# SSD intra-chunk decay weights: dt folded into the exponent bias, two masked exponentials per head, clamped and summed

A Trainium2 kernel in Tile, reviewed for correctness before it was run.

## The reference

~~~python
import math
import jax, jax.numpy as jnp
from jax import lax
import numpy as np
D_MODEL = 1024
BATCH = 1
SEQ = 512
DEPTH = 2
N_EVEN = (DEPTH + 1) // 2
N_ODD = DEPTH // 2
EPS = 1e-6
MLA_HEADS = 16
QK_NOPE = 64
QK_ROPE = 32
V_DIM = 64
Q_LORA = 384
KV_LORA = 256
MLA_W = MLA_HEADS * V_DIM
ROPE_THETA = 10000.0
Q_BLOCK = 128
CONV_W = 1024
CONV_K = 31
SSD_HEAD_DIM = 64
SSD_HEADS = 24
SSD_W = SSD_HEADS * SSD_HEAD_DIM
SSD_GROUPS = 4
SSD_HPG = SSD_HEADS // SSD_GROUPS
SSD_STATE = 128
SSD_CONV_K = 5
SSD_CHUNK = 128
XBC_W = SSD_W + 2 * SSD_GROUPS * SSD_STATE
SC_W = 512
SC_K = 3
E_IN = Q_LORA + KV_LORA + QK_ROPE + MLA_W + 3 * CONV_W
O_IN = SSD_W + XBC_W + 2 * SSD_HEADS + 4 * SC_W
kernel_name = "hybrid_mla_conformer_ssd_shortconv_encoder"
def _offsets(*widths):
    out, acc = [], 0
    for w in widths[:-1]:
        acc += w
        out.append(acc)
    return out
def rms_norm(x, g):
    xf = x.astype(jnp.float32)
    y = xf * lax.rsqrt(jnp.mean(xf * xf, axis=-1, keepdims=True) + EPS)
    return (y * g.astype(jnp.float32)).astype(x.dtype)
def layer_norm(x, g, b):
    xf = x.astype(jnp.float32)
    xc = xf - jnp.mean(xf, axis=-1, keepdims=True)
    var = jnp.mean(xc * xc, axis=-1, keepdims=True)
    return (xc * lax.rsqrt(var + EPS) * g.astype(jnp.float32) + b.astype(jnp.float32)).astype(x.dtype)
def dw_conv(u, w):
    k = w.shape[0]
    return lax.conv_general_dilated(
        u, w[:, None, :].astype(u.dtype), window_strides=(1,), padding=[(k // 2, k // 2)],
        dimension_numbers=("NWC", "WIO", "NWC"), feature_group_count=u.shape[-1])
def rope_tables(seq):
    half = QK_ROPE // 2
    inv = ROPE_THETA ** (-jnp.arange(half, dtype=jnp.float32) / half)
    ang = jnp.arange(seq, dtype=jnp.float32)[:, None] * inv[None, :]
    return jnp.cos(ang), jnp.sin(ang)
def apply_rope(x, cos, sin):
    x1, x2 = jnp.split(x, 2, axis=-1)
    cos = cos.astype(x.dtype)
    sin = sin.astype(x.dtype)
    return jnp.concatenate([x1 * cos - x2 * sin, x2 * cos + x1 * sin], axis=-1)
def mla(q_c, kv_c, k_r, w_uq, q_g, w_ukv, kv_g, cos, sin):
    b, s, _ = q_c.shape
    q = (rms_norm(q_c, q_g) @ w_uq).reshape(b, s, MLA_HEADS, QK_NOPE + QK_ROPE)
    q_nope = q[..., :QK_NOPE]
    q_rope = apply_rope(q[..., QK_NOPE:], cos[None, :, None, :], sin[None, :, None, :])
    kv = (rms_norm(kv_c, kv_g) @ w_ukv).reshape(b, s, MLA_HEADS, QK_NOPE + V_DIM)
    k_nope, v = kv[..., :QK_NOPE], kv[..., QK_NOPE:]
    k_rope = apply_rope(k_r, cos[None], sin[None])
    scale = (QK_NOPE + QK_ROPE) ** -0.5
    nb = s // Q_BLOCK
    def to_blocks(t):
        return jnp.moveaxis(t.reshape(b, nb, Q_BLOCK, *t.shape[2:]), 1, 0)
    def attend(blk):
        qn, qr = blk
        sc = jnp.einsum("bqhd,bkhd->bhqk", qn, k_nope) + jnp.einsum("bqhr,bkr->bhqk", qr, k_rope)
        p = jax.nn.softmax(sc.astype(jnp.float32) * scale, axis=-1).astype(v.dtype)
        return jnp.einsum("bhqk,bkhv->bqhv", p, v)
    o = lax.map(attend, (to_blocks(q_nope), to_blocks(q_rope)))
    return jnp.moveaxis(o, 0, 1).reshape(b, s, MLA_W)
def conformer_conv(a, g, w, bias, ln_g, ln_b):
    u = a * jax.nn.sigmoid(g)
    u = dw_conv(u, w) + bias.astype(u.dtype)
    return jax.nn.silu(layer_norm(u, ln_g, ln_b))
def ssd_scan(xs, dt, a, bm, cm):
    b, s, g, r, p = xs.shape
    l = SSD_CHUNK
    c = s // l
    X = (xs * dt[..., None].astype(xs.dtype)).reshape(b, c, l, g, r, p)
    Bc = bm.reshape(b, c, l, g, -1)
    Cc = cm.reshape(b, c, l, g, -1)
    dA = (dt.astype(jnp.float32) * a.astype(jnp.float32)).reshape(b, c, l, g, r)
    a_cs = jnp.cumsum(jnp.moveaxis(dA, 2, -1), axis=-1)
    tri = jnp.tril(jnp.ones((l, l), dtype=bool))
    L = jnp.exp(jnp.where(tri, a_cs[..., :, None] - a_cs[..., None, :], -jnp.inf))
    cb = jnp.einsum("bclgn,bcsgn->bcgls", Cc, Bc)
    M = (cb[:, :, :, None].astype(jnp.float32) * L).astype(X.dtype)
    y_diag = jnp.einsum("bcgrls,bcsgrp->bclgrp", M, X)
    decay_states = jnp.exp(a_cs[..., -1:] - a_cs).astype(X.dtype)
    states = jnp.einsum("bclgn,bcgrl,bclgrp->bcgrpn", Bc, decay_states, X)
    chunk_cs = jnp.cumsum(jnp.pad(a_cs[..., -1], ((0, 0), (1, 0), (0, 0), (0, 0))), axis=1)
    ctri = jnp.tril(jnp.ones((c + 1, c + 1), dtype=bool))[None, :, :, None, None]
    decay_chunk = jnp.exp(jnp.where(ctri, chunk_cs[:, :, None] - chunk_cs[:, None, :], -jnp.inf)).astype(X.dtype)
    states = jnp.pad(states, ((0, 0), (1, 0), (0, 0), (0, 0), (0, 0), (0, 0)))
    entering = jnp.einsum("bzcgr,bcgrpn->bzgrpn", decay_chunk, states)[:, :-1]
    y_off = jnp.einsum("bclgn,bcgrpn,bcgrl->bclgrp", Cc, entering, jnp.exp(a_cs).astype(X.dtype))
    return (y_diag + y_off).reshape(b, s, g, r, p)
def ssd_mixer(z, xbc, dt_f_raw, dt_b_raw, conv_w, conv_b, dt_bias_f, dt_bias_b,
              a_log_f, a_log_b, d_skip, norm_g):
    b, s, _ = xbc.shape
    gn = SSD_GROUPS * SSD_STATE
    xbc = jax.nn.silu(dw_conv(xbc, conv_w) + conv_b.astype(xbc.dtype))
    xs = xbc[..., :SSD_W].reshape(b, s, SSD_GROUPS, SSD_HPG, SSD_HEAD_DIM)
    bm = xbc[..., SSD_W:SSD_W + gn].reshape(b, s, SSD_GROUPS, SSD_STATE)
    cm = xbc[..., SSD_W + gn:].reshape(b, s, SSD_GROUPS, SSD_STATE)
    dt_f = jax.nn.softplus(dt_f_raw + dt_bias_f).reshape(b, s, SSD_GROUPS, SSD_HPG)
    dt_b = jax.nn.softplus(dt_b_raw + dt_bias_b).reshape(b, s, SSD_GROUPS, SSD_HPG)
    a_f = -jnp.exp(a_log_f).reshape(SSD_GROUPS, SSD_HPG)
    a_b = -jnp.exp(a_log_b).reshape(SSD_GROUPS, SSD_HPG)
    flip = lambda t: jnp.flip(t, axis=1)
    y_fwd = ssd_scan(xs, dt_f, a_f, bm, cm)
    y_bwd = flip(ssd_scan(flip(xs), flip(dt_b), a_b, flip(bm), flip(cm)))
    y = y_fwd + y_bwd + d_skip.reshape(SSD_GROUPS, SSD_HPG, 1).astype(xs.dtype) * xs
    y = y.reshape(b, s, SSD_W) * jax.nn.silu(z)
    gw = SSD_W // SSD_GROUPS
    y = rms_norm(y.reshape(b, s, SSD_GROUPS, gw), norm_g.reshape(SSD_GROUPS, gw))
    return y.reshape(b, s, SSD_W)
def short_conv(g_b, g_c, h, w):
    return g_b * dw_conv(g_c * h, w)
def even_layer(x, norm_g, w_in, w_uq, q_g, w_ukv, kv_g, conv_w, conv_b, ln_g, ln_b, w_out, cos, sin):
    u = rms_norm(x, norm_g) @ w_in
    q_c, kv_c, k_r, z_b, glu_a, glu_g, z_a = jnp.split(
        u, _offsets(Q_LORA, KV_LORA, QK_ROPE, MLA_W, CONV_W, CONV_W, CONV_W), axis=-1)
    o_b = mla(q_c, kv_c, k_r, w_uq, q_g, w_ukv, kv_g, cos, sin) * jax.nn.silu(z_b)
    o_a = conformer_conv(glu_a, glu_g, conv_w, conv_b, ln_g, ln_b) * jax.nn.silu(z_a)
    return x + (jnp.concatenate([o_b, o_a], axis=-1) @ w_out).astype(x.dtype)
def odd_layer(x, norm_g, w_in, conv_c_w, conv_c_b, dt_bias_f, dt_bias_b, a_log_f, a_log_b,
              d_skip, ssd_g, conv_d_w, w_out):
    u = rms_norm(x, norm_g) @ w_in
    z_c, xbc, dt_f, dt_b, g_b, g_c, h_d, z_d = jnp.split(
        u, _offsets(SSD_W, XBC_W, SSD_HEADS, SSD_HEADS, SC_W, SC_W, SC_W, SC_W), axis=-1)
    o_c = ssd_mixer(z_c, xbc, dt_f, dt_b, conv_c_w, conv_c_b, dt_bias_f, dt_bias_b,
                    a_log_f, a_log_b, d_skip, ssd_g)
    o_d = short_conv(g_b, g_c, h_d, conv_d_w) * jax.nn.silu(z_d)
    return x + (jnp.concatenate([o_c, o_d], axis=-1) @ w_out).astype(x.dtype)
def setup_inputs(seed: int = 0) -> dict:
    key = jax.random.key(seed)
    ks = iter(jax.random.split(key, 32))
    nrm = lambda shape, scale: jax.random.normal(next(ks), shape, jnp.float32) * scale
    gain = lambda shape: 1.0 + 0.05 * jax.random.normal(next(ks), shape, jnp.float32)
    NE, NO = N_EVEN, N_ODD
    def dt_bias(shape):
        dt = jnp.exp(jax.random.uniform(next(ks), shape, jnp.float32,
                                        minval=math.log(1e-3), maxval=math.log(1e-1)))
        return dt + jnp.log(-jnp.expm1(-dt))
    def a_log(shape):
        return jnp.log(jax.random.uniform(next(ks), shape, jnp.float32, minval=1.0, maxval=16.0))
    return {
        "x": nrm((BATCH, SEQ, D_MODEL), 1.0),
        "norm_e": gain((NE, D_MODEL)),
        "w_in_e": nrm((NE, D_MODEL, E_IN), D_MODEL ** -0.5),
        "w_uq": nrm((NE, Q_LORA, MLA_HEADS * (QK_NOPE + QK_ROPE)), Q_LORA ** -0.5),
        "q_norm": gain((NE, Q_LORA)),
        "w_ukv": nrm((NE, KV_LORA, MLA_HEADS * (QK_NOPE + V_DIM)), KV_LORA ** -0.5),
        "kv_norm": gain((NE, KV_LORA)),
        "conv_a_w": nrm((NE, CONV_K, CONV_W), CONV_K ** -0.5),
        "conv_a_b": nrm((NE, CONV_W), 0.02),
        "ln_a_g": gain((NE, CONV_W)),
        "ln_a_b": nrm((NE, CONV_W), 0.02),
        "w_out_e": nrm((NE, MLA_W + CONV_W, D_MODEL), (MLA_W + CONV_W) ** -0.5),
        "norm_o": gain((NO, D_MODEL)),
        "w_in_o": nrm((NO, D_MODEL, O_IN), D_MODEL ** -0.5),
        "conv_c_w": nrm((NO, SSD_CONV_K, XBC_W), SSD_CONV_K ** -0.5),
        "conv_c_b": nrm((NO, XBC_W), 0.02),
        "dt_bias_f": dt_bias((NO, SSD_HEADS)),
        "dt_bias_b": dt_bias((NO, SSD_HEADS)),
        "a_log_f": a_log((NO, SSD_HEADS)),
        "a_log_b": a_log((NO, SSD_HEADS)),
        "d_skip": gain((NO, SSD_HEADS)),
        "ssd_norm": gain((NO, SSD_W)),
        "conv_d_w": nrm((NO, SC_K, SC_W), SC_K ** -0.5),
        "w_out_o": nrm((NO, SSD_W + SC_W, D_MODEL), (SSD_W + SC_W) ** -0.5),
        "final_norm": gain((D_MODEL,)),
    }
def reference(x, norm_e, w_in_e, w_uq, q_norm, w_ukv, kv_norm, conv_a_w, conv_a_b, ln_a_g, ln_a_b,
              w_out_e, norm_o, w_in_o, conv_c_w, conv_c_b, dt_bias_f, dt_bias_b, a_log_f, a_log_b,
              d_skip, ssd_norm, conv_d_w, w_out_o, final_norm):
    cos, sin = rope_tables(x.shape[1])
    for i in range(DEPTH):
        j = i // 2
        if i % 2 == 0:
            x = even_layer(x, norm_e[j], w_in_e[j], w_uq[j], q_norm[j], w_ukv[j], kv_norm[j],
                           conv_a_w[j], conv_a_b[j], ln_a_g[j], ln_a_b[j], w_out_e[j], cos, sin)
        else:
            x = odd_layer(x, norm_o[j], w_in_o[j], conv_c_w[j], conv_c_b[j], dt_bias_f[j], dt_bias_b[j],
                          a_log_f[j], a_log_b[j], d_skip[j], ssd_norm[j], conv_d_w[j], w_out_o[j])
    return rms_norm(x, final_norm)
_drawn_inputs = setup_inputs
def setup_inputs(seed=0):
    import zlib
    import numpy as np
    out = dict(_drawn_inputs(seed))
    spreads = {}
    factors = {'q_norm': 8.0,
     'kv_norm': 8.0,
     'conv_a_b': 4.955,
     'ln_a_g': 12.315,
     'ln_a_b': 33.08,
     'conv_c_b': 44.442,
     'd_skip': 200.0,
     'norm_o': 2.953,
     'dt_bias_f': 9.47,
     'a_log_f': 14.109,
     'a_log_b': 3.463,
     'ssd_norm': 31.319}
    for name, (base, spread) in spreads.items():
        noise = np.random.default_rng([zlib.crc32(name.encode()), seed]).standard_normal(out[name].shape)
        drawn = base * np.exp(spread * noise) if base else spread * noise
        out[name] = __import__('jax').numpy.asarray(drawn.astype(out[name].dtype))
    for name, factor in factors.items():
        out[name] = (out[name] * factor).astype(out[name].dtype)
    return out
~~~

## The kernel before

This version passed the check below.

Parts that the change does not touch are left out, as marked.

~~~python
from contextlib import ExitStack
import concourse.bass as bass
import concourse.tile as tile
from concourse import mybir
F32 = mybir.dt.float32
F32R = mybir.dt.float32r
I32 = mybir.dt.int32
BF16 = mybir.dt.bfloat16
AF = mybir.ActivationFunctionType
ALU = mybir.AluOpType
AX = mybir.AxisListType
PSUM = bass.MemoryType.PSUM
P = 128
S = 512
NT = 4
D = 1024
KT = 8
EPS = 1e-6
HEADS = 16
QK = 96
NOPE = 64
ROPE = 32
HD = 64
GRP = 4
HPG = 6
GW = 384
SH = 24
PC = {}
# ... lines 29 to 34 left out
NPC = _o
RC = {}
# ... lines 37 to 40 left out
NRC = _o
KC = {}
# ... lines 43 to 46 left out
NKC = _o
def conv_ranges(k):
    r = []
    for j in range(k):
        d = j - k // 2
        if d == 0:
            continue
        lo, hi = max(0, -d), min(S, S - d)
        r.append((j, slice(lo, hi), slice(lo + d, hi + d)))
    return r
EARLY = ("qkv", "a", "g", "uq", "uv", "uk", "zb", "za")
class Weights:
    def __init__(self, tc, pool, slabs, ahead, raw_bufs, bufs):
        self.tc, self.pool, self.slabs = tc, pool, slabs
        self.ahead, self.raw_bufs, self.bufs = ahead, raw_bufs, bufs
        self.ready, self.i = [], 0
    def _prepare(self):
# ... lines 64 to 67 left out
        raw = self.pool.tile([P, 1152], F32, name="w_raw", tag="w_raw", bufs=self.raw_bufs)[:, :kt * n]
        nc.sync.dma_start(raw, ap)
        hi = self.pool.tile([P, 1152], F32R, name="w_hi", tag="w_hi", bufs=self.bufs)[:, :kt * n]
        lo = self.pool.tile([P, 1152], F32R, name="w_lo", tag="w_lo", bufs=self.bufs)[:, :kt * n]
# ... lines 72 to 78 left out
    def next(self, key):
        self.fetch(self.ahead + 1)
        k, hi, lo = self.ready.pop(0)
        assert k == key, (k, key)
        return hi, lo
OUT_E = (list(range(8)), [4, 5, 6, 7, 0, 1, 2, 3])
# ... lines 85 to 92 left out
def weight_slabs(A):
    out = []
    def block(key, ap, n, step):
        for k0 in range(0, ap.shape[1], step):
            k1 = min(k0 + step, ap.shape[1])
            out.append((key, ap[:, k0:k1, :].rearrange("p k n -> p (k n)"), k1 - k0, n))
    for b in range(2):
# ... lines 100 to 133 left out
ODD_TILES = odd_tiles()
def trunk(ctx, tc, A, out, dbg=None):
    nc = tc.nc
    V, G, SC, T = nc.vector, nc.gpsimd, nc.scalar, nc.tensor
    cp = ctx.enter_context(tc.tile_pool(name="const", bufs=1))
    wp = ctx.enter_context(tc.tile_pool(name="wts", bufs=1))
    wd = ctx.enter_context(tc.tile_pool(name="wide", bufs=1))
    dr = ctx.enter_context(tc.tile_pool(name="dr", bufs=1, space=bass.MemoryType.DRAM))
    bg = ctx.enter_context(tc.tile_pool(name="big", bufs=1))
    layer = ExitStack()
    pg = layer.enter_context(tc.tile_pool(name="even", bufs=1, reuse_waits="tile"))
    ps = ctx.enter_context(tc.tile_pool(name="ps", bufs=1, space=PSUM))
    banks = {"acc": 3, "cv": 1, "sb": 2, "tp": 2}
    npage = {"keep": 16, "att": 21, "keys": 4}
    def page(name, tag, dt=F32):
        return pg.tile([P, S], dt, name=name, tag=tag, bufs=npage[tag])
    def wide(name):
        return wd.tile([P, D], F32, name=name, tag="wide", bufs=4)
    def small(shape, name, bufs=2, dt=F32):
        return cp.tile(shape, dt, name=name, tag=name, bufs=bufs)
    def row(name):
        r = cp.tile([P, D], F32, name="gain", tag="gain", bufs=1)
        nc.sync.dma_start(r, A[name])
        return r
    def bank(tag):
        return ps.tile([P, S], F32, name=tag, tag=tag, bufs=banks[tag])
# ... lines 160 to 162 left out
    ne = cp.tile([P, KT], F32, name="ne")
    nc.sync.dma_start(ne, A["ne"])
    warm = cp.tile([P, 1], F32, name="warm")
    V.memset(warm, 0.0)
    SC.activation(warm, warm, AF.Tanh)
    W = Weights(tc, wp, weight_slabs(A), ahead=1, raw_bufs=2, bufs=3)
    kc = cp.tile([P, NKC], F32, name="kc")
    pc = cp.tile([P, NPC], F32, name="pc")
    rc = cp.tile([P, NRC], F32, name="rc")
# ... lines 172 to 195 left out
    def split_psum(hi, lo, src, gain=None):
# ... lines 197 to 199 left out
        else:
            SC.activation(hi, src, AF.Copy, scale=gain)
            V.scalar_tensor_tensor(lo, src, gain, hi.bitcast(F32), op0=ALU.mult, op1=ALU.subtract)
    def transposed(blocks, tag="tp", rows=P):
# ... lines 204 to 207 left out
    def halves_square(part, x, h):
        j = small([P, S], "junk", bufs=1, dt=BF16)
        SC.activation(j, x[:, h * S:(h + 1) * S], AF.Square, accum_out=part[:, h:h + 1])
        if h == 0:
# ... lines 212 to 222 left out
    def big(name):
        return bg.tile([P, KT, S], F32R, name=name, tag="big", bufs=2)
    def normT(x_tiles, gain, parts, tags):
        hi, lo = big("xT_hi"), big("xT_lo")
        for t in range(NT):
            r, tt = rstd(x_tiles[t], parts[t]), slice(t * P, (t + 1) * P)
            for h in range(2):
                c, hh, kk = page("xn", "keep"), slice(h * S, (h + 1) * S), slice(4 * h, 4 * h + 4)
                V.scalar_tensor_tensor(c, x_tiles[t][:, hh], r, gain[:, hh], op0=ALU.mult, op1=ALU.mult)
                tp = transposed([c[:, k * P:(k + 1) * P] for k in range(4)], tags[t % 2][h])
                split_psum(hi[:, kk, tt], lo[:, kk, tt], tp.rearrange("p (k l) -> p k l", k=4))
# ... lines 234 to 243 left out
    def mm_tm(key, xT, nslabs, n, tags, last=1):
# ... lines 245 to 247 left out
        for s in range(nslabs):
# ... lines 249 to 253 left out
            for t in range(NT):
                if accs[t] is None:
                    accs[t] = bank(tags[t])
                tt = slice(t * P, (t + 1) * P)
                for i, (k1, wh, wl) in enumerate(steps):
                    kk = range(wh.shape[1])
# ... lines 260 to 267 left out
    def gate(dst, z):
        SC.activation(dst, z, AF.Tanh, scale=0.5)
        V.scalar_tensor_tensor(dst, dst, 1.0, z, op0=ALU.add, op1=ALU.mult)
    def split_pages(src, new, pair=None):
# ... lines 272 to 298 left out
    for t in range(NT):
        for h in range(2):
            j = small([P, S], "junk", bufs=1, dt=BF16)
            SC.activation(j, x_t[t][:, h * S:(h + 1) * S], AF.Square, accum_out=ss2[:, t, h:h + 1])
    ms = small([P, 4], "ss")
# ... lines 304 to 307 left out
    for b in range(2):
        for t, a in mm_tm("qkv", xg, 3, 336, four(b)):
            SC.activation(qkv[t][:, b * 336:(b + 1) * 336], a[:, :336], AF.Copy, scale=r4[:, t:t + 1])
    rd = dr.tile([NT, P], F32, name="rd")
    nc.sync.dma_start(rd.rearrange("t q -> q t"), r4)
    rb = page("rb", "att")
    nc.sync.dma_start(rb, rd.rearrange("(o t) q -> o (t q)", o=1).broadcast_to([P, S]))
    xT = [], []
    xh, xl = big("xT_hi"), big("xT_lo")
    for k in range(KT):
        V.scalar_tensor_tensor(xt[k], xt[k], ne[:, k:k + 1], rb, op0=ALU.mult, op1=ALU.mult)
        SC.copy(xh[:, k], xt[k])
        (V if k % 2 else G).tensor_tensor(xl[:, k], xt[k], xh[:, k].bitcast(F32), op=ALU.subtract)
# ... lines 321 to 323 left out
    def rope(dst, src, shape, c, s, name, G=V):
        tmp = pg.tile(shape, F32, name="rope_" + name, tag="rope_" + name, bufs=2)
        ix = (slice(None),) * (len(shape) - 1)
        a, b = ix + (slice(0, 16),), ix + (slice(16, 32),)
        G.tensor_tensor(tmp[a], src[b], s[a], op=ALU.mult)
        G.tensor_tensor(tmp[b], src[a], s[b], op=ALU.mult)
        G.tensor_tensor(dst, src, c, op=ALU.mult)
        G.tensor_tensor(dst, dst, tmp, op=ALU.add)
    kr = pg.tile([P, NT, 96], F32, name="kr")
    G.memset(kr[:, :, :ROPE], 0.0)
    cT = {}
    for nm, o, w in (("q_norm", 0, 384), ("kv_norm", 384, 256)):
        ss = small([P, 4], "ss")
        rs = small([P, 4], "rs")
        for t in range(NT):
            j = small([P, S], "junk", bufs=1, dt=BF16)
            SC.activation(j[:, :w], qkv[t][:, o:o + w], AF.Square, accum_out=ss[:, t:t + 1])
        mean_eps(ss, ss, w)
# ... lines 342 to 355 left out
    cw = pg.tile([P, 8, 31], F32, name="cw")
    G.tensor_scalar(cw.rearrange("p a b -> p (a b)"), pcs("conv_a_w"), 0.5, 0.0, op0=ALU.mult, op1=ALU.add)
    lg = cp.tile([P, 4, 8], F32, name="lg")
# ... lines 359 to 361 left out
    def glu():
        pa, pgt = mm_cm("a", xT), mm_cm("g", xT)
        ut = page("u", "keep")
        SC.activation(ut, pgt, AF.Tanh, scale=0.5)
        V.scalar_tensor_tensor(ut, ut, 1.0, pa, op0=ALU.add, op1=ALU.mult)
        return ut
    SIDE = (14, 16, 13, 17, 12, 18, 11, 19)
    def conv31(ct, ut):
        c, w = bank("cv"), pg.tile([P, D], F32, name="side", tag="side", bufs=1)
        side, t = w[:, :S], w[:, S:]
        wt = lambda j: cw[:, ct, j:j + 1]
        SC.activation(c, ut, AF.Identity, scale=wt(15), bias=pcs("conv_a_b", ct))
        taps = {j: (o, i) for j, o, i in taps31}
        for n, j in enumerate(SIDE):
# ... lines 376 to 384 left out
        cs = pg.tile([P, S], F32, name="cs", tag="cs", bufs=1)
        SC.copy(cs, c)
        G.tensor_tensor(ut, cs, side, op=ALU.add)
    QS = float(QK) ** -0.5
    cb = lambda c: c.rearrange("p t (o i d) -> p t o i d", o=1, i=1).broadcast_to([P, NT, 2, 2, ROPE])
    cosb, sinb = cb(cos), cb(sin)
    keys = [[page("k_t", "keys", F32R) for part in range(2)] for j in range(2)]
    tp = transposed([kr[:, t] for t in range(NT)], "tp", 96)
    for j, r in enumerate((slice(NOPE, 96), slice(0, NOPE))):
        split_psum(*(k[r] for k in keys[j]), tp[r])
    QR, KR = (slice(0, 96), slice(64, 192)), (slice(0, 96), slice(0, 128))
    def up_proj():
        q_tm = pg.tile([P, NT, 2, 192], F32, name="q_tm", tag="m6", bufs=2)
        v_tm = pg.tile([P, NT, 256], F32, name="v_tm", tag="v", bufs=2)
        for t, a in mm_tm("uq", cT["q_norm"], 1, 384, ("acc",) * 4):
            SC.activation(q_tm[:, t].rearrange("p j d -> p (j d)"), a[:, :384], AF.Copy, scale=QS)
            qr = q_tm[:, t, :, NOPE:2 * NOPE].rearrange("p j (i d) -> p j i d", i=2)
            rope(qr, qr, [P, 2, 2, ROPE], cosb[:, t], sinb[:, t], "q")
# ... lines 403 to 405 left out
    def up_keys():
        a = mm_cm("uk", cT["kv_norm"], 2)
        for j, r in enumerate((slice(0, NOPE), slice(NOPE, P))):
            split_psum(*(k[r] for k in keys[j]), a[r])
    def probs(q_tm, n, j, sums):
# ... lines 411 to 416 left out
        for q in range(NT):
            s = bank("sb")
            qs = slice(q * P, (q + 1) * P)
            for n, (l, r) in enumerate(((qh, kh), (qh, kl), (ql, kh))):
                T.matmul(s, l[:, qs], r, start=n == 0, stop=n == 2)
            mx = small([P, 1], "mx", bufs=4)
            V.tensor_reduce(mx, s, axis=AX.X, op=ALU.max, negate=True)
            p = page("p", "att")
            SC.activation(p, s, AF.Exp, bias=mx, accum_out=sums[:, q:q + 1])
            pr.append(p)
        return pr
    sd = dr.tile([8, 2, NT, P], F32, name="sums_d")
# ... lines 429 to 494 left out
    st = [small([P, 2, 6], "bn", bufs=4) for _ in range(NT)]
    for h in range(2):
        for t in range(NT):
            tp = transposed([u[h * 4 + j][:, t * P:(t + 1) * P] for j in range(4)], "tp")
            V.bn_stats(st[t][:, h], tp)
    mv = small([P, NT, 2], "mv", bufs=1)
    rs = small([P, 2, 4], "rs2", bufs=1)
    for t in range(NT):
        V.bn_aggr(mv[:, t], st[t])
    ve = small([P, 4], "ve")
    V.tensor_scalar(ve, mv[:, :, 1], EPS, None, op0=ALU.add)
    rsqrt(rs[:, 0], ve, 4)
    V.tensor_tensor(rs[:, 1], mv[:, :, 0], rs[:, 0], op=ALU.mult)
    ld = dr.tile([2, NT, P], F32, name="ln_d")
    nc.sync.dma_start(ld.rearrange("h t q -> q h t"), rs)
    lb = [page("ln_b", "keys") for _ in range(2)]
    for h in range(2):
        nc.sync.dma_start(lb[h], ld[h].rearrange("(o t) q -> o (t q)", o=1).broadcast_to([P, S]))
    gate_a(6)
    gate_a(7)
    for ct in range(8):
        th, v, y = page("ln_th", "att"), page("ln_v", "att"), u[ct]
        V.tensor_tensor(y, y, lb[0], op=ALU.mult)
        V.tensor_tensor(y, y, lb[1], op=ALU.subtract)
        SC.activation(th, y, AF.Tanh, bias=lg[:, 1, ct:ct + 1], scale=lg[:, 0, ct:ct + 1])
        SC.activation(v, y, AF.Identity, bias=lg[:, 3, ct:ct + 1], scale=lg[:, 2, ct:ct + 1])
        V.scalar_tensor_tensor(v, th, 1.0, v, op0=ALU.add, op1=ALU.mult)
        G.tensor_tensor(oT[8 + ct], oT[8 + ct], v, op=ALU.mult)
    oh, ol = (a + b for a, b in zip(ob, split_pages(oT[8:], None, (big("o_hi"), big("o_lo")))))
    x1 = []
    for t in range(NT):
        x1.append(wide("x1"))
        nc.sync.dma_start(x1[t], A["x"][t * P:(t + 1) * P, :])
    parts = [small([P, 4], "part", bufs=4) for _ in range(NT)]
    for h in range(2):
        c = slice(h * S, (h + 1) * S)
        o = [[p[2 * i + j] for i in OUT_E[h] for j in range(2)] for p in (oh, ol)]
        for t, a in mm_tm("oe", o, 8, 512, four(h), 2 if h else 1):
            V.tensor_tensor(x1[t][:, c], a, x1[t][:, c], op=ALU.add)
            halves_square(parts[t], x1[t], h)
    if dbg == "even":
        for t in range(NT):
            nc.sync.dma_start(out[t * P:(t + 1) * P, :], x1[t])
        layer.close()
        return
    x1d = dr.tile([S, D], F32, name="x1d")
    for t in range(NT):
        nc.sync.dma_start(x1d[t * P:(t + 1) * P, :], x1[t])
    xT = normT(x1, row("norm_o"), parts, (("cv", "acc"), ("acc", "acc")))
    layer.close()
    pg = ctx.enter_context(tc.tile_pool(name="odd", bufs=1, reuse_waits="tile"))
    npage = {"keep": 4}
    def bc(col, n, w):
        return col.rearrange("p (n o) -> p n o", o=1).broadcast_to([P, n, w])
    def over_t(row, n):
        return row.rearrange("p (o n) -> p o n", o=1).broadcast_to([P, NT, n])
    NH = 2 * SH
    def one(shape, name, dt=F32):
        return pg.tile(shape, dt, name=name)
    def tmp(name, tag, bufs, shape=(P, S), dt=F32):
        return pg.tile(list(shape), dt, name=name, tag=tag, bufs=bufs)
    def prow(nm):
        return rc[:, RC[nm][0]:RC[nm][0] + RC[nm][1]]
    zg = [tmp("zg", "zg", GRP, (P, NT, GW)) for _ in range(GRP)]
    dtr = one([P, NT, NH], "dtr")
    taps5, taps3 = conv_ranges(5), conv_ranges(3)
    def conv5(key, i, c):
        z = mm_cm(key, xT)
        w = lambda j: pc[:, PC["conv_c_w"][0] + i * 5 + j:PC["conv_c_w"][0] + i * 5 + j + 1]
        d = tmp("c5t", "c5", 3)
        SC.activation(c, z, AF.Identity, scale=w(2), bias=pcs("conv_c_b", i))
        for j, o, ii in taps5:
            V.scalar_tensor_tensor(c[:, o], z[:, ii], w(j), c[:, o], op0=ALU.mult, op1=ALU.add)
        SC.activation(d, c, AF.Tanh, scale=0.5)
        V.scalar_tensor_tensor(c, d, 1.0, c, op0=ALU.add, op1=ALU.mult)
    oF = [None] * 16
    c4 = lambda t: t.rearrange("p (c l) -> p c l", c=NT)
    inp = [dict() for _ in range(GRP)]
    sc = {}
    def channel_tile(kind, i):
        if kind == "z":
            n = GW if i else GW + NH
            for t, a in mm_tm("z", xT, 3 if i else 4, n, four(1 - i % 2)):
                if not i:
                    V.tensor_tensor(dtr[:, t], a[:, GW:GW + NH], prow("dt_bias"), op=ALU.add)
                gate(zg[i][:, t], a[:, :GW])
        elif kind == "C":
            inp[i]["C"] = tmp("CT", "CT", 2)
            conv5("C", 16 + i, inp[i]["C"])
            inp[i]["x"] = tmp("xs", "xs", 2, (P, NT, GW))
        elif kind == "B":
            bt = tmp("BT", "BT", 1)
            conv5("B", 12 + i, bt)
            tp = transposed([bt[:, t * P:(t + 1) * P] for t in range(NT)], "sb")
            inp[i]["B"], inp[i]["Bt"] = bt, tmp("Bt", "Bt", 1)
            SC.copy(inp[i]["Bt"], tp)
        elif kind == "x":
            c = tmp("c5", "c5", 3)
            conv5("x", i, c)
            tp = transposed([c[:, t * P:(t + 1) * P] for t in range(NT)], "sb")
            g, j = divmod(i, 3)
            SC.copy(inp[g]["x"][:, :, j * P:(j + 1) * P], c4(tp))
        elif kind == "h":
            sc["h"] = tmp("sc_h", "c5", 3)
            SC.copy(sc["h"], mm_cm("h", xT))
        elif kind == "gc":
            z, hp = mm_cm("gc", xT), sc["h"]
            V.tensor_tensor(hp, z, hp, op=ALU.mult)
            c = oF[i] = page("oF", "keep")
            SC.activation(c, hp, AF.Copy, scale=cdw[:, i, 1:2])
            for j, o, ii in taps3:
                V.scalar_tensor_tensor(c[:, o], hp[:, ii], cdw[:, i, j:j + 1], c[:, o], op0=ALU.mult, op1=ALU.add)
        elif kind == "gb":
            z = mm_cm("gb", xT)
            V.tensor_tensor(oF[i], z, oF[i], op=ALU.mult)
        else:
            z = mm_cm("zd", xT)
            gate(sc["h"], z)
            G.tensor_tensor(oF[i], oF[i], sc["h"], op=ALU.mult)
    todo = iter(ODD_TILES)
    def fill(n):
        for _ in range(n):
            kind_i = next(todo, None)
            if kind_i:
                channel_tile(*kind_i)
    fill(2)
    d1, d2, d3, dt = (one([P, NT, NH], n) for n in ("d1", "d2", "d3", "dt"))
    V.scalar_tensor_tensor(d1, dtr, -1.0, dtr, op0=ALU.mult, op1=ALU.min)
    SC.activation(d1, d1, AF.Exp)
    V.tensor_scalar(d2, d1, 2.0, None, op0=ALU.add)
    V.reciprocal(d2, d2)
    V.tensor_tensor(d1, d1, d2, op=ALU.mult)
    V.tensor_tensor(d2, d1, d1, op=ALU.mult)
    V.tensor_scalar(d3, d2, 1.0 / 17, None, op0=ALU.mult)
    for k in (15, 13, 11, 9, 7, 5, 3):
        V.scalar_tensor_tensor(d3, d3, 1.0 / k, d2, op0=ALU.add, op1=ALU.mult)
    V.scalar_tensor_tensor(d3, d3, 1.0, d1, op0=ALU.add, op1=ALU.mult)
    V.tensor_scalar(dtr, dtr, 0.0, None, op0=ALU.max)
    V.scalar_tensor_tensor(dt, d3, 2.0, dtr, op0=ALU.mult, op1=ALU.add)
    aexp = one([P, NH], "aexp")
    SC.activation(aexp, prow("a_log"), AF.Exp)
    V.scalar_tensor_tensor(d1, dt, -1.0, over_t(aexp, NH), op0=ALU.mult, op1=ALU.mult)
    nacs = one([P, NT, NH], "nacs")
    acs = dr.tile([2, SH, S], F32, name="acs")
    back = bank("tp")
    for d in range(2):
        tp = transposed([d1[:, t, d * SH:(d + 1) * SH] for t in range(NT)], "tp", SH)
        cs = tmp("cs", "c5", 3)[:SH]
        for c in range(NT):
            o, i, z = cs[:, c * P:(c + 1) * P], tp[:, c * P:(c + 1) * P], ident[:SH]
            if d:
                o, i = o[:, ::-1], i[:, ::-1]
            V.tensor_tensor_scan(o, i, z, 0.0, op0=ALU.add, op1=ALU.bypass)
        nc.sync.dma_start(acs[d], cs)
        for c in range(NT):
            T.transpose(back[:, c * NH + d * SH:c * NH + (d + 1) * SH], cs[:, c * P:(c + 1) * P], ident[:SH, :SH])
    V.tensor_scalar(nacs, back[:, :NT * NH].rearrange("p (t h) -> p t h", t=NT), -1.0, None, op0=ALU.mult)
    tot = bank("tp")[:, :NT * NH].rearrange("p (t h) -> p t h", t=NT)
    for d, l in ((0, P - 1), (1, 0)):
        T.matmul(tot[:, :, d * SH:(d + 1) * SH], ident[:, l:l + 1].broadcast_to([P, P]),
                 nacs[:, :, d * SH:(d + 1) * SH], start=d == 0, stop=d == 1, skip_group_check=True)
    dec, ea, eA = d2, d3, dtr
    SC.activation(eA, tot, AF.Exp, scale=-1.0)
    V.tensor_tensor(dec, tot, nacs, op=ALU.subtract)
    V.tensor_scalar(dec, dec, -1.0, 0.0, op0=ALU.mult, op1=ALU.min)
    SC.activation(dec, dec, AF.Exp)
    SC.activation(ea, nacs, AF.Exp, scale=-1.0)
    V.tensor_scalar(ea, ea, 0.25, None, op0=ALU.mult)
    V.tensor_scalar(dt, dt, 0.5, None, op0=ALU.mult)
    V.tensor_tensor(dec, dec, dt, op=ALU.mult)
    dsk = one([P, SH], "dsk")
    V.tensor_scalar(dsk, prow("d_skip"), 0.5, None, op0=ALU.mult)
    cdw = one([P, 4, 3], "cdw")
    V.tensor_scalar(cdw.rearrange("p a b -> p (a b)"), pcs("conv_d_w"), 0.5, None, op0=ALU.mult)
    def gw(name, bufs):
        return tmp(name, name, bufs, (P, GW))
    h3 = lambda t: t.rearrange("p (h d) -> p h d", d=HD)
    masks = [kcs(n).rearrange("p (o l) -> p o l", o=1).broadcast_to([P, NT, P]) for n in ("mask_f", "mask_b")]
    def heads(g):
        return [slice(d * SH + g * HPG, d * SH + (g + 1) * HPG) for d in range(2)]
    def ssd_prepare(g):
        CT, BT, Bt, xs = (inp[g][k] for k in ("C", "B", "Bt", "x"))
        hs = heads(g)
        cb = bank("tp")
        for c in range(NT):
            cc = slice(c * P, (c + 1) * P)
            T.matmul(cb[:, cc], BT[:, cc], CT[:, cc], start=c == 0, stop=c == 3, skip_group_check=True)
        cbm = [tmp("cbm", "cbm", 4) for _ in range(2)]
        for d in range(2):
            V.tensor_tensor(c4(cbm[d]), c4(cb), masks[d], op=ALU.mult)
        St = [[None] * NT for _ in range(2)]
        for d in range(2):
            seq = list(range(NT)) if d == 0 else list(range(NT - 1, -1, -1))
            prev = None
            for n, c in enumerate(seq[:-1]):
                w = gw("gt", 4)
                V.tensor_tensor(h3(w), h3(xs[:, c]), bc(dec[:, c, hs[d]], HPG, HD), op=ALU.mult)
                sp = bank("tp")
                T.matmul(sp[:, :GW], Bt[:, c * P:(c + 1) * P], w, start=True, stop=True)
                st = gw("St", 12)
                if prev is None:
                    SC.copy(st, sp[:, :GW])
                else:
                    G.tensor_tensor(h3(st), h3(prev), bc(eA[:, c, hs[d]], HPG, HD), op=ALU.mult)
                    V.tensor_tensor(st, sp[:, :GW], st, op=ALU.add)
                prev = St[d][seq[n + 1]] = st
        return cbm, St
    ahead = []
    def decays(n):
        while len(ahead) <= min(n, SH - 1):
            e = wide("e").rearrange("p (d s) -> p d s", d=2)
            src = acs[:, len(ahead)].rearrange("d (o s) -> o d s", o=1)
            nc.sync.dma_start(e, src.broadcast_to([P, 2, S]))
            ahead.append(e)
    def ssd_pairs(g, cbm, St, fills):
        CT, xs = inp[g]["C"], inp[g]["x"]
        hs = heads(g)
        for j in range(3):
            pr = slice(j * P, (j + 1) * P)
            yd = bank("cv")
            for i in range(2):
                hh = g * HPG + 2 * j + i
                hf, hb = hh, SH + hh
                decays(hh + 2)
                rb = ahead[hh]
                e, f = rb[:, 0], tmp("f", "f", 3)
                for c in range(NT):
                    cc = slice(c * P, (c + 1) * P)
                    SC.activation(f[:, cc], cbm[0][:, cc], AF.Copy, scale=dt[:, c, hf:hf + 1])
                    V.scalar_tensor_tensor(f[:, cc], cbm[1][:, cc], dt[:, c, hb:hb + 1], f[:, cc],
                                           op0=ALU.mult, op1=ALU.add)
                for c in range(NT):
                    cc = slice(c * P, (c + 1) * P)
                    SC.activation(e[:, cc], rb[:, 0, cc], AF.Identity, bias=nacs[:, c, hf:hf + 1])
                    V.scalar_tensor_tensor(e[:, cc], rb[:, 1, cc], nacs[:, c, hb:hb + 1], e[:, cc],
                                           op0=ALU.add, op1=ALU.min)
                SC.activation(e, e, AF.Exp)
                V.tensor_tensor(f, e, f, op=ALU.mult)
                for c in range(NT):
                    o = c * P + i * HD
                    T.matmul(yd[:, o:o + HD], f[:, c * P:(c + 1) * P],
                             xs[:, c, (2 * j + i) * HD:(2 * j + i + 1) * HD],
                             start=(i == 0 and c == 0), stop=(i == 1 and c == NT - 1), skip_group_check=True)
            yt = xs[:, :, pr]
            yd4 = yd.rearrange("p (c h d) -> p c h d", c=NT, h=2)
            y4 = yt.rearrange("p c (h d) -> p c h d", h=2)
            for i in range(2):
                hh = g * HPG + 2 * j + i
                V.scalar_tensor_tensor(y4[:, :, i], y4[:, :, i], dsk[:, hh:hh + 1], yd4[:, :, i],
                                       op0=ALU.mult, op1=ALU.add)
            for d in range(2):
                c0 = 1 - d
                yo = bank("tp")
                for n in range(3):
                    c = c0 + n
                    T.matmul(yo[:, n * P:(n + 1) * P], CT[:, c * P:(c + 1) * P], St[d][c][:, pr],
                             start=n == 0, stop=n == 2, skip_group_check=True)
                yw = gw("gt", 4)
                e2 = ea[:, c0:c0 + 3, hs[d].start + 2 * j:hs[d].start + 2 * j + 2]
                q4 = lambda a: a[:, :GW].rearrange("p (c h d) -> p c h d", c=3, h=2)
                V.tensor_tensor(q4(yw), q4(yo), e2.rearrange("p c (h o) -> p c h o", o=1).broadcast_to([P, 3, 2, HD]),
                                op=ALU.mult)
                yc = yt[:, c0:c0 + 3]
                V.tensor_tensor(yc, yc, yw.rearrange("p (c d) -> p c d", c=3), op=ALU.add)
            zj = zg[g][:, :, pr]
            G.tensor_tensor(yt, yt, zj, op=ALU.mult)
            fill(fills[j])
    def ssd_finish(g):
        xs = inp[g]["x"]
        rs = small([P, 4], "rs")
        ss = small([P, 4], "ss")
        for c in range(NT):
            j = small([P, S], "junk", bufs=1, dt=BF16)
            SC.activation(j[:, :GW], xs[:, c], AF.Square, accum_out=ss[:, c:c + 1])
        mean_eps(ss, ss, GW, 4 * EPS)
        rsqrt(rs, ss, 4)
        for c in range(NT):
            V.tensor_scalar(xs[:, c], xs[:, c], rs[:, c:c + 1], None, op0=ALU.mult)
        for j in range(3):
            i = 3 * g + j
            tp = transposed([xs[:, c, j * P:(j + 1) * P] for c in range(NT)])
            if g < GRP - 1:
                oF[4 + i] = zg[g].rearrange("p c d -> p (c d)")[:, j * S:(j + 1) * S]
                SC.activation(oF[4 + i], tp, AF.Copy, scale=pcs("ssd_norm", i))
            else:
                hi, lo = tmp("o_hi", *(("c5", 3), ("c5", 3), ("CT", 2))[j], dt=F32R), \
                    tmp("o_lo", *(("c5", 3), ("BT", 1), ("CT", 2))[j], dt=F32R)
                split_psum(hi, lo, tp, pcs("ssd_norm", i))
                last.append((hi, lo))
    last = []
    fill(7)
    pre = ssd_prepare(0)
    for g in range(GRP):
        ssd_pairs(g, *pre, ((2, 2, 1), (3, 3, 3), (3, 3, 3), (3, 3, 2))[g])
        if g < GRP - 1:
            pre = ssd_prepare(g + 1)
        ssd_finish(g)
    free = []
    def more():
        if not free:
            free.extend(page("o_s", "keep", F32R) for _ in range(4))
            for _ in range(2):
                z = tmp("o_s", "zg", GRP, (P, NT * GW), F32R)
                free.extend(z[:, k * S:(k + 1) * S] for k in range(3))
        return free.pop(0)
    oh, ol = split_pages(oF[:13], more, (big("o_hi"), big("o_lo")))
    oh, ol = oh + [h for h, _ in last], ol + [l for _, l in last]
    x1 = []
    for t in range(NT):
        x1.append(wide("x1"))
        nc.sync.dma_start(x1[t], x1d[t * P:(t + 1) * P, :])
    fg = row("norm_f")
    parts = [small([P, 4], "part", bufs=4) for _ in range(NT)]
    for h in range(2):
        c = slice(h * S, (h + 1) * S)
        for t, a in mm_tm("oo", (oh, ol), 8, 512, four(h), 3 if h else 1):
            V.tensor_tensor(x1[t][:, c], a, x1[t][:, c], op=ALU.add)
            halves_square(parts[t], x1[t], h)
            if h:
                r = rstd(part=parts[t])
                for i in range(2):
                    o = slice(i * S, (i + 1) * S)
                    if i and t < NT - 1:
                        SC.activation(x1[t][:, o], x1[t][:, o], AF.Copy, scale=r)
                        G.tensor_tensor(x1[t][:, o], x1[t][:, o], fg[:, o], op=ALU.mult)
                    else:
                        V.scalar_tensor_tensor(x1[t][:, o], x1[t][:, o], r, fg[:, o], op0=ALU.mult, op1=ALU.mult)
                    nc.sync.dma_start(out[t * P:(t + 1) * P, o], x1[t][:, o])
def _layouts(inp):
    import numpy as np
    f = lambda n: np.asarray(inp[n])
    c = np.ascontiguousarray
    A = {}
    A["x"] = c(f("x")[0])
    cols = lambda v: v.reshape(-1, P).T
    dw = lambda w: w.T.reshape(-1, P, w.shape[0]).transpose(1, 0, 2).reshape(P, -1)
    pc = {"q_norm": cols(f("q_norm")[0]), "kv_norm": cols(f("kv_norm")[0]),
          "conv_a_w": dw(f("conv_a_w")[0]), "conv_a_b": cols(f("conv_a_b")[0]), "ln_g": cols(f("ln_a_g")[0]),
          "ln_b": cols(f("ln_a_b")[0]), "conv_c_w": dw(f("conv_c_w")[0]),
          "conv_c_b": cols(f("conv_c_b")[0]), "ssd_norm": cols(f("ssd_norm")[0]), "conv_d_w": dw(f("conv_d_w")[0])}
    A["pc"] = c(np.concatenate([pc[n] for n in PC], axis=1))
    row = np.concatenate([f("dt_bias_f")[0], f("dt_bias_b")[0], f("a_log_f")[0], f("a_log_b")[0], f("d_skip")[0]])
    A["rc"] = c(np.broadcast_to(row, (P, NRC)))
    A["xT"] = c(f("x")[0].T.reshape(KT, P, S))
    A["ne"] = c(cols(f("norm_e")[0]))
    for n, v in (("norm_o", f("norm_o")[0]), ("norm_f", f("final_norm"))):
        A[n] = c(np.broadcast_to(v, (P, D)))
    i = np.arange(P)
    half = ROPE // 2
    inv = np.float32(10000.0) ** (-np.arange(half, dtype=np.float32) / np.float32(half))
    ang = (np.arange(S, dtype=np.float32)[:, None] * inv[None, :]).astype(np.float32)
    cs, sn = np.cos(ang), np.sin(ang)
    tok = lambda a: a.reshape(NT, P, ROPE).transpose(1, 0, 2).reshape(P, -1)
    kc = {"ident": np.eye(P), "mask_f": 0.25 * (i[:, None] <= i[None, :]), "mask_b": 0.25 * (i[:, None] >= i[None, :]),
          "cos": tok(np.concatenate([cs, cs], 1)), "sin": tok(np.concatenate([-sn, sn], 1))}
    A["kc"] = c(np.concatenate([kc[n] for n in KC], axis=1).astype(np.float32))
    kp = lambda w: w.reshape(-1, P, w.shape[1])
    cm = lambda w: w.reshape(KT, P, -1, P).transpose(2, 1, 0, 3)
    w = f("w_in_e")[0]
    A["w_qkv"] = c(kp(w[:, :672]).reshape(KT, P, 2, 336).transpose(2, 1, 0, 3))
    t = cm(w[:, 672:])
    first = {"zb": 0, "a": 8, "g": 16, "za": 24}
    order = []
    for k in even_tiles():
        if k in first:
            order.append(first[k])
            first[k] += 1
    A["w_cm_e"] = c(t[order].reshape(32, P, 1024))
    w_uq = f("w_uq")[0].reshape(-1, 8, 2, QK)
    w_uq = np.concatenate([w_uq[:, :, 0], w_uq[:, :, 1, NOPE:], w_uq[:, :, 1, :NOPE]], axis=2).reshape(-1, HEADS * QK)
    A["w_uq"] = c(kp(w_uq).reshape(3, P, 4, 384).transpose(2, 1, 0, 3).reshape(4, P, 1152))
    w = f("w_ukv")[0].reshape(2, P, HEADS, 2, 64)
    A["w_uk"] = c(w[:, :, :, 0].reshape(2, P, 8, 128).transpose(2, 1, 0, 3).reshape(8, P, 256))
    A["w_uv"] = c(w[:, :, :, 1].reshape(2, P, 4, 256).transpose(2, 1, 0, 3).reshape(4, P, 512))
    wo = lambda w, order: c(kp(w)[order].reshape(8, 2, P, 2, 512).transpose(3, 0, 2, 1, 4).reshape(2, 8, P, 1024))
    A["w_out_e"] = wo(f("w_out_e")[0], list(range(16)))
    w = f("w_in_o")[0]
    tm = lambda w: c(kp(w).transpose(1, 0, 2))
    A["w_z0"] = tm(np.concatenate([w[:, :384], w[:, 4096:4144]], axis=1))
    A["w_z"] = c(kp(w[:, 384:1536]).reshape(KT, P, 3, 384).transpose(2, 1, 0, 3))
    t = cm(np.concatenate([w[:, 1536:4096], w[:, 4144:]], axis=1))
    first = {"x": 0, "B": 12, "C": 16, "gb": 20, "gc": 24, "h": 28, "zd": 32}
    order = [first[k] + i for k, i in ODD_TILES if k != "z"]
    A["w_cm_o"] = c(t[order].reshape(36, P, 1024))
    A["w_out_o"] = wo(f("w_out_o")[0], list(range(12, 16)) + list(range(12)))
    return A
def _program(arrays, dbg=None):
    import concourse.bacc as bacc
    nc = bacc.Bacc("TRN2", target_bir_lowering=False, num_devices=1)
    A = {n: nc.dram_tensor("in_" + n, a.shape, mybir.dt.from_np(a.dtype), kind="ExternalInput").ap()
         for n, a in arrays.items()}
    out = nc.dram_tensor("out", (S, D), F32, kind="ExternalOutput").ap()
    with tile.TileContext(nc) as tc, ExitStack() as ctx:
        trunk(ctx, tc, A, out, dbg)
    return nc
def kernel(**inputs):
    from concourse.bass_utils import run_bass_kernel_spmd
    arrays = _layouts(inputs)
    nc = _program(arrays)
    r = run_bass_kernel_spmd(nc, [{"in_" + n: a for n, a in arrays.items()}], core_ids=[0])
    return r.results[0]["out"].reshape(1, S, D)
~~~

## The change

The per-head construction of the intra-chunk matrix is shortened. The logarithm of dt is added once to `nacs`, so a single ScalarE `Exp` with a per-partition bias yields decay times dt for each direction. One wide VectorE instruction then clamps both directions and multiplies them by the masked C·B products, and one add merges them. This replaces the per-chunk dt scaling and the per-chunk min on VectorE with two wide instructions.

~~~diff
--- before.py
+++ after.py
@@ -661,8 +661,11 @@
     SC.activation(ea, nacs, AF.Exp, scale=-1.0)
     V.tensor_scalar(ea, ea, 0.25, None, op0=ALU.mult)
     V.tensor_scalar(dt, dt, 0.5, None, op0=ALU.mult)
     V.tensor_tensor(dec, dec, dt, op=ALU.mult)
+    V.tensor_scalar(d1, dt, 1e-37, None, op0=ALU.max)
+    SC.activation(d1, d1, AF.Ln)
+    V.tensor_tensor(nacs, nacs, d1, op=ALU.add)
     dsk = one([P, SH], "dsk")
     V.tensor_scalar(dsk, prow("d_skip"), 0.5, None, op0=ALU.mult)
     cdw = one([P, 4, 3], "cdw")
     V.tensor_scalar(cdw.rearrange("p a b -> p (a b)"), pcs("conv_d_w"), 0.5, None, op0=ALU.mult)
@@ -678,11 +681,11 @@
         cb = bank("tp")
         for c in range(NT):
             cc = slice(c * P, (c + 1) * P)
             T.matmul(cb[:, cc], BT[:, cc], CT[:, cc], start=c == 0, stop=c == 3, skip_group_check=True)
-        cbm = [tmp("cbm", "cbm", 4) for _ in range(2)]
+        cbm = tmp("cbm", "cbm", 2, (P, 2, S))
         for d in range(2):
-            V.tensor_tensor(c4(cbm[d]), c4(cb), masks[d], op=ALU.mult)
+            V.tensor_tensor(c4(cbm[:, d]), c4(cb), masks[d], op=ALU.mult)
         St = [[None] * NT for _ in range(2)]
         for d in range(2):
             seq = list(range(NT)) if d == 0 else list(range(NT - 1, -1, -1))
             prev = None
@@ -715,22 +718,15 @@
             for i in range(2):
                 hh = g * HPG + 2 * j + i
                 hf, hb = hh, SH + hh
                 decays(hh + 2)
-                rb = ahead[hh]
-                e, f = rb[:, 0], tmp("f", "f", 3)
-                for c in range(NT):
-                    cc = slice(c * P, (c + 1) * P)
-                    SC.activation(f[:, cc], cbm[0][:, cc], AF.Copy, scale=dt[:, c, hf:hf + 1])
-                    V.scalar_tensor_tensor(f[:, cc], cbm[1][:, cc], dt[:, c, hb:hb + 1], f[:, cc],
-                                           op0=ALU.mult, op1=ALU.add)
-                for c in range(NT):
-                    cc = slice(c * P, (c + 1) * P)
-                    SC.activation(e[:, cc], rb[:, 0, cc], AF.Identity, bias=nacs[:, c, hf:hf + 1])
-                    V.scalar_tensor_tensor(e[:, cc], rb[:, 1, cc], nacs[:, c, hb:hb + 1], e[:, cc],
-                                           op0=ALU.add, op1=ALU.min)
-                SC.activation(e, e, AF.Exp)
-                V.tensor_tensor(f, e, f, op=ALU.mult)
+                rb, f = ahead[hh], tmp("f", "f", 3)
+                for d, hd in ((0, hf), (1, hb)):
+                    for c in range(NT):
+                        cc = slice(c * P, (c + 1) * P)
+                        SC.activation(rb[:, d, cc], rb[:, d, cc], AF.Exp, bias=nacs[:, c, hd:hd + 1])
+                V.scalar_tensor_tensor(rb, rb, 1e38, cbm, op0=ALU.min, op1=ALU.mult)
+                V.tensor_tensor(f, rb[:, 0], rb[:, 1], op=ALU.add)
                 for c in range(NT):
                     o = c * P + i * HD
                     T.matmul(yd[:, o:o + HD], f[:, c * P:(c + 1) * P],
                              xs[:, c, (2 * j + i) * HD:(2 * j + i + 1) * HD],
~~~

## The check

The check is the build for the chip, then a run in the instruction-level simulator with its race detector on. The run must end, and the outputs must be finite and agree with the reference within bounds. The ways it can end:

A. it passes
B. a data race: two accesses to the same memory (SBUF, PSUM or DRAM) that nothing orders, a PSUM bank conflict among them
C. a semaphore race: a wait that different increments can meet, or an increment or clear that is not ordered with a wait and can change what the wait sees
D. deadlock or hang: instructions wait on each other for ever, whether the build finds the cycle, the simulator stops, or the run times out
E. NaN or inf turns up in an output or on the way
F. wrong values: finite, but they differ from the reference by more than the check allows
G. a read of memory that was never written or still holds another tile's data, or an access out of bounds
H. the build refuses the kernel: no space, an operand or instruction that the hardware rules do not allow, or a check of the builder such as low-precision accumulation
I. the chip stops the program with an error

## The review, before the run

**Algebra.** The old code formed `exp(min(ef, eb)) * (cbm_f*dt_f + cbm_b*dt_b)`. The new code forms `exp(ef+ln dt_f)*cbm_f + exp(eb+ln dt_b)*cbm_b`. Each mask keeps the half whose exponent is non-positive, and the diagonal belongs to both. `dt` is already halved when its logarithm is taken, as the old `scale=dt[...]` was. The two forms agree in exact arithmetic.

**Ordering and reuse of `nacs` and `d1`.** `dec` and `ea` read `nacs` earlier in program order than `V.tensor_tensor(nacs, nacs, d1, op=ALU.add)`, so Tile orders the overwrite after them. The matmul into `tot` also reads `nacs` earlier. `d1` was last read by the transposes into `tp`; `d2`, `d3` and `dtr` carry `dec`, `ea` and `eA`. No later reader needs the unmodified `nacs`. Safe.

**Slots.** `cbm` goes from four [P,512] slots to two [P,2,512] slots, the same 8 KiB per partition. One tile per group with two slots still lets group g+1 be prepared after group g. `rb` stays in `wide` with bufs=4 and `decays(hh + 2)` holds three. Safe.

**Shapes and operands.** `rb` and `cbm` are both [P,2,S], and `c4(cbm[:, d])` is [P,4,128]. All SBUF inputs start at partition 0. Both constants fit fp32. Every byte read was written by the DMA or the mask multiply. PSUM use and the `yd` accumulation flags are unchanged.

**Logarithm input.** Forward bias reaches about -6.9*9.47 = -65, and the raw term has a spread near 3. So dt stays around 1e-34 or larger, and the 1e-37 floor prevents ln(0).

**Exponential over the unmasked square (least trusted).** `SC.activation(rb[:, d, cc], rb[:, d, cc], AF.Exp, bias=nacs[:, c, hd:hd + 1])` now runs on the whole 128×128 block, including the half where the exponent is positive. The old code took the min of the two directions first, so its argument was never materially above zero.

For the backward direction, `a_log_b` is ln U(1,16) times 3.463. U = 8.5 gives a ≈ 1650. With dt near 0.01 that is about 16 per token, and about 2000 across a 128-token chunk. fp32 exp overflows above about 88.7, and ln dt near -5 does not help. Six or so tokens on the wrong side of the diagonal already give +inf. Forward heads with `a_log_f` near 39 go much further.

The later `V.scalar_tensor_tensor(rb, rb, 1e38, cbm, op0=ALU.min, op1=ALU.mult)` does turn inf into 1e38, and 1e38 times a masked zero is 0. The final output need not contain inf. However, the ScalarE instruction has already stored inf in SBUF, and a check on intermediate finiteness stops there. Everything before the change avoids this: `dec` is clamped with `op1=ALU.min` before its exp, and `ea` and `eA` have non-positive arguments.

**Precision, second doubt.** On the diagonal the old exponent cancelled to exactly zero and dt multiplied afterwards. Now ln dt is rounded at the ulp of `nacs`. A backward cumulative sum of 1e6 has ulp 0.06, giving up to about 3 percent error in the diagonal weight. A forward head combining bias near -21 with `a_log_f` near 39 can reach more than 5e8, where the ulp is at least 32, so ln dt near -22 may vanish or be badly rounded. If the run survives the inf, this could still give wrong values.

**Races, semaphores, hang.** Tile generates all waits and there is no new manual synchronisation. `Ln` needs only a table load, which is normally inserted automatically.

Chances: A 0.19, B 0.01, C 0.01, D 0.01, E 0.56, F 0.19, G 0.01, H 0.01, I 0.01.

Forecast: E.

## The result

The version produced NaN or inf.

~~~text
NonfiniteError: dt.float32@e_5573_set+512:[[1024, 128], [1, 128]]_acted has 7869 nonfinite elements, 48.028564453125%
~~~

## The repair

A later version passed the same check. Against the failing version:

~~~diff
--- before.py
+++ after.py
@@ -656,41 +656,39 @@
     dec, ea, eA = d2, d3, dtr
     SC.activation(eA, tot, AF.Exp, scale=-1.0)
     V.tensor_tensor(dec, tot, nacs, op=ALU.subtract)
     V.tensor_scalar(dec, dec, -1.0, 0.0, op0=ALU.mult, op1=ALU.min)
     SC.activation(dec, dec, AF.Exp)
     SC.activation(ea, nacs, AF.Exp, scale=-1.0)
     V.tensor_scalar(ea, ea, 0.25, None, op0=ALU.mult)
     V.tensor_scalar(dt, dt, 0.5, None, op0=ALU.mult)
     V.tensor_tensor(dec, dec, dt, op=ALU.mult)
-    V.tensor_scalar(d1, dt, 1e-37, None, op0=ALU.max)
-    SC.activation(d1, d1, AF.Ln)
-    V.tensor_tensor(nacs, nacs, d1, op=ALU.add)
+    nacsb = nacs.rearrange("p t (d h) -> p d t h", d=2)
     dsk = one([P, SH], "dsk")
     V.tensor_scalar(dsk, prow("d_skip"), 0.5, None, op0=ALU.mult)
     cdw = one([P, 4, 3], "cdw")
     V.tensor_scalar(cdw.rearrange("p a b -> p (a b)"), pcs("conv_d_w"), 0.5, None, op0=ALU.mult)
     def gw(name, bufs):
         return tmp(name, name, bufs, (P, GW))
     h3 = lambda t: t.rearrange("p (h d) -> p h d", d=HD)
     masks = [kcs(n).rearrange("p (o l) -> p o l", o=1).broadcast_to([P, NT, P]) for n in ("mask_f", "mask_b")]
     def heads(g):
         return [slice(d * SH + g * HPG, d * SH + (g + 1) * HPG) for d in range(2)]
     def ssd_prepare(g):
         CT, BT, Bt, xs = (inp[g][k] for k in ("C", "B", "Bt", "x"))
         hs = heads(g)
         cb = bank("tp")
         for c in range(NT):
             cc = slice(c * P, (c + 1) * P)
             T.matmul(cb[:, cc], BT[:, cc], CT[:, cc], start=c == 0, stop=c == 3, skip_group_check=True)
-        cbm = tmp("cbm", "cbm", 2, (P, 2, S))
+        cbm = [tmp("cbm", "cbm", 4) for _ in range(2)]
         for d in range(2):
-            V.tensor_tensor(c4(cbm[:, d]), c4(cb), masks[d], op=ALU.mult)
+            V.tensor_tensor(c4(cbm[d]), c4(cb), masks[d], op=ALU.mult)
         St = [[None] * NT for _ in range(2)]
         for d in range(2):
             seq = list(range(NT)) if d == 0 else list(range(NT - 1, -1, -1))
             prev = None
             for n, c in enumerate(seq[:-1]):
                 w = gw("gt", 4)
                 V.tensor_tensor(h3(w), h3(xs[:, c]), bc(dec[:, c, hs[d]], HPG, HD), op=ALU.mult)
                 sp = bank("tp")
                 T.matmul(sp[:, :GW], Bt[:, c * P:(c + 1) * P], w, start=True, stop=True)
@@ -713,25 +711,31 @@
         CT, xs = inp[g]["C"], inp[g]["x"]
         hs = heads(g)
         for j in range(3):
             pr = slice(j * P, (j + 1) * P)
             yd = bank("cv")
             for i in range(2):
                 hh = g * HPG + 2 * j + i
                 hf, hb = hh, SH + hh
                 decays(hh + 2)
-                rb, f = ahead[hh], tmp("f", "f", 3)
+                rb, f = ahead[hh], tmp("f", "f", 3, (P, 2, S))
                 for d, hd in ((0, hf), (1, hb)):
                     for c in range(NT):
                         cc = slice(c * P, (c + 1) * P)
-                        SC.activation(rb[:, d, cc], rb[:, d, cc], AF.Exp, bias=nacs[:, c, hd:hd + 1])
-                V.scalar_tensor_tensor(rb, rb, 1e38, cbm, op0=ALU.min, op1=ALU.mult)
-                V.tensor_tensor(f, rb[:, 0], rb[:, 1], op=ALU.add)
+                        SC.activation(f[:, d, cc], cbm[d][:, cc], AF.Copy, scale=dt[:, c, hd:hd + 1])
+                rb4 = rb.rearrange("p d (c l) -> p d c l", c=NT)
+                V.tensor_tensor(rb4, rb4, nacsb[:, :, :, hh:hh + 1].broadcast_to([P, 2, NT, P]), op=ALU.add)
+                e = rb[:, 0]
+                V.tensor_tensor(e, rb[:, 0], rb[:, 1], op=ALU.min)
+                SC.activation(e, e, AF.Exp)
+                V.tensor_tensor(f[:, 0], f[:, 0], f[:, 1], op=ALU.add)
+                f = f[:, 0]
+                V.tensor_tensor(f, e, f, op=ALU.mult)
                 for c in range(NT):
                     o = c * P + i * HD
                     T.matmul(yd[:, o:o + HD], f[:, c * P:(c + 1) * P],
                              xs[:, c, (2 * j + i) * HD:(2 * j + i + 1) * HD],
                              start=(i == 0 and c == 0), stop=(i == 1 and c == NT - 1), skip_group_check=True)
             yt = xs[:, :, pr]
             yd4 = yd.rearrange("p (c h d) -> p c h d", c=NT, h=2)
             y4 = yt.rearrange("p c (h d) -> p c h d", h=2)
             for i in range(2):
~~~

## Which parts matter

Each of these was run through the same check:

- only the part of the repair at lines 665 to 667 (from `V.tensor_scalar(d1, dt, 1e-37, None, op0=ALU.max)`) of the failing version: produced NaN or inf, as before
- only the part of the repair at lines 722 to 722 (from `rb, f = ahead[hh], tmp("f", "f", 3)`) of the failing version: was refused by the build ("AssertionError: tensor_tensor free size mismatch: AP[0] has 1024 elements per partition, AP[1] has 512 elements per partition /   line 889, in kernel: nc = _program(arrays) /   line 884, in _program: trunk(ctx, tc, A, out, dbg)")
- the repair without its part at lines 685 to 687 (from `cbm = tmp("cbm", "cbm", 2, (P, 2, S))`) of the failing version: was refused by the build ("AssertionError: activation partition size mismatch: AP[0] has 128 partitions, AP[1] has 2 partitions /   line 893, in kernel: nc = _program(arrays) /   line 888, in _program: trunk(ctx, tc, A, out, dbg)")
- the repair without its part at lines 722 to 722 (from `rb, f = ahead[hh], tmp("f", "f", 3)`) of the failing version: was refused by the build ("IndexError: too many indices for AP: access pattern is 2-dimensional, but 3 were indexed /   line 893, in kernel: nc = _program(arrays) /   line 888, in _program: trunk(ctx, tc, A, out, dbg)")

## Why

The fault is in the per-head loop of `ssd_pairs`:

`SC.activation(rb[:, d, cc], rb[:, d, cc], AF.Exp, bias=nacs[:, c, hd:hd + 1])`

For each chunk, partition s holds the source token and the free index l the target. The argument is `acs[l] - acs[s] + ln dt[s]`. The cumulative sums add up negative terms. In the forward direction the difference is therefore non-positive for s <= l, and in the backward direction for s >= l. `mask_f` and `mask_b` keep exactly those halves. The new line takes the exponential of the whole 128 x 128 block, so in the other half the argument grows with the distance between the tokens. Above about 88.7 an fp32 exponential is infinite.

The next line, `V.scalar_tensor_tensor(rb, rb, 1e38, cbm, op0=ALU.min, op1=ALU.mult)`, would turn inf into 1e38 and then into 0 under the mask. It comes one instruction too late: the ScalarE result already holds nonfinite values when the check looks at it.

The message fits this arithmetic:

- The pattern `[[1024, 128], [1, 128]]` is one [128, 128] block of a tile with 1024 elements per partition, which is the shape of `rb[:, d, cc]`.
- 7869 of 16384 elements are nonfinite, which is the printed 48.03%.
- A strict triangle has 128 * 127 / 2 = 8128 elements, so 259 of them stayed finite.
- The first two off-diagonals hold 127 + 126 = 253 elements. That agrees with overflow from about the third token past the diagonal, or roughly 30 to 45 in the exponent per token on average, since dt differs from token to token.

If the `+512` counts elements, the block is direction 1, chunk 0, the backward half. The message does not state the unit. Which head `e_5573` belongs to is not counted out here.

The old code could not reach this point. It added the biases, took the minimum of the two directions, and only then ran `SC.activation(e, e, AF.Exp)`. Away from the diagonal one direction is always non-positive, and on the diagonal both are zero, so the argument never rises materially above zero.

The repair restores that order. The lines that remove the fault are `V.tensor_tensor(e, rb[:, 0], rb[:, 1], op=ALU.min)` placed before `SC.activation(e, e, AF.Exp)`. This is a cure and does not merely silence the check, because the positive exponents are discarded before the exponential.

The other lines serve that form:

- Removing the three `Ln` lines does not cure it. That part alone "produced NaN or inf, as before", which also clears the logarithm as the needed cause. The removal belongs to the repair because dt is again a factor, through `AF.Copy, scale=dt[:, c, hd:hd + 1]`, and must not also sit in `nacs`.
- `nacsb` is only a view, used to add both directions in one wide instruction.
- The change of `cbm` back to a list and the wider `f` are shape matters. The runs that used only the `f` line, or left out the `cbm` or the `f` lines, were all refused for shapes or indexing. They say nothing about the overflow.

No run isolates the exponential lines alone. The smallest cure that would keep two exponentials is probably to clamp each argument from above before `Exp`, in the manner of `dec` with `op1=ALU.min`, but at a bound above the largest ln dt and not at 0.0, because with ln dt in `nacs` a kept argument is positive where the halved dt exceeds 1. It is not run.

Two things stay open: whether the elements are inf or NaN, which the message does not say, and whether the failing version would have met the value bounds without the overflow. Folding ln dt into a large `nacs` loses low bits, and no run measured that.

## On a chip

The overflow itself probably does no harm on a chip: the Trainium skill ("ScalarE: Activation LUTs") says `exp` overflows far positive and maps +Inf to +Inf, it names no error for that, and by the code the following `min` with 1e38 and the masked zero would remove it. How VectorE takes the minimum with inf is not shown, and neither is whether the rounded ln dt would have given values outside the bounds.

## The review in hindsight

The review named both the cause and the letter. The deciding step was to notice that the instruction "now runs on the whole 128×128 block, including the half where the exponent is positive", and to put real input factors into it: `a_log_b` times 3.463 gives a decay near 1650 and about 16 per token, which passes 88.7 within a few tokens. It then separated the stored intermediate from the final output. It saw that the later `min` with 1e38 and the masked zero would clean the result, and that the ScalarE write comes first.

The comparison with `dec`, which is clamped before its exponential, was the right supporting evidence from unchanged code. The estimate of about six tokens was for one assumed decay and dt. The reported count fits about three, in a head that is not identified, so the two do not conflict. The precision doubt about ln dt inside `nacs` stays open, because no run reached the point where it would show.

## What to carry to other kernels

When a change moves an exponential ahead of a mask, minimum or clamp, work out the argument over the whole block, masked half included, with the real input scales. A clamp and then a zero mask after the exponential may save the result (a multiplied zero mask alone would not, since inf times 0 is NaN), but the infinite value has already been stored and a check on intermediate values stops there. Bound the argument before `Exp`, as the passing versions do with `ALU.min`, and check that the bound leaves the arguments of the kept half unchanged.
